# A change to a kernel

A Trainium2 kernel in Tile. Each change is traced through the code before it is run; then its result is given, and at the end why.

## The reference

~~~python
import math
import jax, jax.numpy as jnp
from jax import lax
import numpy as np
D_MODEL = 1024
BATCH = 1
SEQ = 1024
DEPTH = 2
N_A_LAYERS = max(1, DEPTH // 2)
N_B_LAYERS = DEPTH - N_A_LAYERS
A_HEADS = D_MODEL // 128
A_HEAD_DIM = 64
A_V_DIM = 2 * A_HEAD_DIM
A_QK_WIDTH = A_HEADS * 2 * A_HEAD_DIM
A_V_WIDTH = A_HEADS * A_V_DIM
LAMBDA_INIT_BASE = 0.8
LAMBDA_INIT_AMP = 0.6
LAMBDA_INIT_RATE = 0.3
ROPE_THETA = 500000.0
ROT_DIM = A_HEAD_DIM // 4
B_HEADS = D_MODEL // 64
B_HEAD_DIM = 64
B_WIDTH = B_HEADS * B_HEAD_DIM
D_FF = -(-8 * D_MODEL // (3 * 256)) * 256
Q_BLOCK = 128
EPS = 1e-6
kernel_name = 'yoco_diff_stickbreaking_trunk'
def rms_norm(x, g):
    x32 = x.astype(jnp.float32)
    y = x32 * lax.rsqrt(jnp.mean(x32 * x32, axis=-1, keepdims=True) + EPS)
    return (y * g.astype(jnp.float32)).astype(x.dtype)
def rope_tables(seq):
    pos = jnp.arange(seq, dtype=jnp.float32)
    inv_freq = ROPE_THETA ** (-jnp.arange(0, ROT_DIM, 2, dtype=jnp.float32) / ROT_DIM)
    ang = pos[:, None] * inv_freq[None, :]
    return jnp.cos(ang), jnp.sin(ang)
def apply_partial_rope(t, cos, sin):
    half = ROT_DIM // 2
    t1 = t[..., :half].astype(jnp.float32)
    t2 = t[..., half:ROT_DIM].astype(jnp.float32)
    r1 = t1 * cos - t2 * sin
    r2 = t2 * cos + t1 * sin
    return jnp.concatenate([r1.astype(t.dtype), r2.astype(t.dtype), t[..., ROT_DIM:]], axis=-1)
def to_blocks(t):
    b, h, s, d = t.shape
    return t.reshape(b, h, s // Q_BLOCK, Q_BLOCK, d).transpose(2, 0, 1, 3, 4)
def from_blocks(o):
    nb, b, h, qb, d = o.shape
    return o.transpose(1, 0, 3, 2, 4).reshape(b, nb * qb, h, d)
def diff_attention(h, w_qkv, w_o, lq1, lk1, lq2, lk2, subln_g, lambda_init, cos, sin):
    b, s, _ = h.shape
    qkv = h @ w_qkv
    q, k, v = jnp.split(qkv, [A_QK_WIDTH, 2 * A_QK_WIDTH], axis=-1)
    q = q.reshape(b, s, 2 * A_HEADS, A_HEAD_DIM).transpose(0, 2, 1, 3)
    k = k.reshape(b, s, 2 * A_HEADS, A_HEAD_DIM).transpose(0, 2, 1, 3)
    v = v.reshape(b, s, A_HEADS, A_V_DIM).transpose(0, 2, 1, 3)
    q = apply_partial_rope(q, cos, sin)
    k = apply_partial_rope(k, cos, sin)
    f32 = jnp.float32
    lam = (jnp.exp(jnp.sum(lq1.astype(f32) * lk1.astype(f32)))
           - jnp.exp(jnp.sum(lq2.astype(f32) * lk2.astype(f32))) + lambda_init)
    scale = A_HEAD_DIM ** -0.5
    kpos = jnp.arange(s)
    n_blocks = s // Q_BLOCK
    def block(args):
        qb, start = args
        sc = jnp.einsum('bhqd,bhkd->bhqk', qb, k).astype(f32) * scale
        qpos = start + jnp.arange(Q_BLOCK)
        mask = kpos[None, :] <= qpos[:, None]
        p = jax.nn.softmax(jnp.where(mask, sc, -jnp.inf), axis=-1)
        p = p.reshape(b, A_HEADS, 2, Q_BLOCK, s)
        a = p[:, :, 0] - lam * p[:, :, 1]
        return jnp.einsum('bhqk,bhkd->bhqd', a.astype(v.dtype), v)
    o = lax.map(block, (to_blocks(q), jnp.arange(n_blocks) * Q_BLOCK))
    o = from_blocks(o)
    o = rms_norm(o, subln_g) * (1.0 - lambda_init)
    return o.reshape(b, s, A_V_WIDTH).astype(h.dtype) @ w_o
def stick_breaking_attention(h, w_q, w_o, k, v):
    b, s, _ = h.shape
    q = (h @ w_q).reshape(b, s, B_HEADS, B_HEAD_DIM).transpose(0, 2, 1, 3)
    f32 = jnp.float32
    scale = B_HEAD_DIM ** -0.5
    kpos = jnp.arange(s)
    n_blocks = s // Q_BLOCK
    def block(args):
        qb, start = args
        z = jnp.einsum('bhqd,bhkd->bhqk', qb, k).astype(f32) * scale
        qpos = start + jnp.arange(Q_BLOCK)
        mask = kpos[None, :] < qpos[:, None]
        log_beta = jax.nn.log_sigmoid(z)
        log_1m = jnp.where(mask, jax.nn.log_sigmoid(-z), 0.0)
        between = lax.cumsum(log_1m, axis=3, reverse=True) - log_1m
        a = jnp.where(mask, jnp.exp(log_beta + between), 0.0)
        return jnp.einsum('bhqk,bhkd->bhqd', a.astype(v.dtype), v)
    o = lax.map(block, (to_blocks(q), jnp.arange(n_blocks) * Q_BLOCK))
    o = from_blocks(o).reshape(b, s, B_WIDTH)
    return o @ w_o
def swiglu(h, w_gate_up, w_down):
    gate, up = jnp.split(h @ w_gate_up, 2, axis=-1)
    return (jax.nn.silu(gate) * up) @ w_down
def setup_inputs(seed: int = 0) -> dict:
    key = jax.random.key(seed)
    ks = jax.random.split(key, 24)
    f32 = jnp.float32
    def w(k, shape, fan_in):
        return jax.random.normal(k, shape, f32) * (fan_in ** -0.5)
    def gain(k, shape):
        return 1.0 + 0.02 * jax.random.normal(k, shape, f32)
    return {
        'x': jax.random.normal(ks[0], (BATCH, SEQ, D_MODEL), f32),
        'a_w_qkv': w(ks[1], (N_A_LAYERS, D_MODEL, 2 * A_QK_WIDTH + A_V_WIDTH), D_MODEL),
        'a_w_o': w(ks[2], (N_A_LAYERS, A_V_WIDTH, D_MODEL), A_V_WIDTH),
        'a_lambda_q1': 0.1 * jax.random.normal(ks[3], (N_A_LAYERS, A_HEAD_DIM), f32),
        'a_lambda_k1': 0.1 * jax.random.normal(ks[4], (N_A_LAYERS, A_HEAD_DIM), f32),
        'a_lambda_q2': 0.1 * jax.random.normal(ks[5], (N_A_LAYERS, A_HEAD_DIM), f32),
        'a_lambda_k2': 0.1 * jax.random.normal(ks[6], (N_A_LAYERS, A_HEAD_DIM), f32),
        'a_subln_g': gain(ks[7], (N_A_LAYERS, A_V_DIM)),
        'kv_norm_g': gain(ks[8], (D_MODEL,)),
        'kv_w': w(ks[9], (D_MODEL, 2 * B_WIDTH), D_MODEL),
        'b_w_q': w(ks[10], (N_B_LAYERS, D_MODEL, B_WIDTH), D_MODEL),
        'b_w_o': w(ks[11], (N_B_LAYERS, B_WIDTH, D_MODEL), B_WIDTH),
        'mix_pre_g': gain(ks[12], (DEPTH, D_MODEL)),
        'mix_post_g': gain(ks[13], (DEPTH, D_MODEL)),
        'ffn_pre_g': gain(ks[14], (DEPTH, D_MODEL)),
        'ffn_post_g': gain(ks[15], (DEPTH, D_MODEL)),
        'ffn_w_gate_up': w(ks[16], (DEPTH, D_MODEL, 2 * D_FF), D_MODEL),
        'ffn_w_down': w(ks[17], (DEPTH, D_FF, D_MODEL), D_FF),
    }
def reference(x, a_w_qkv, a_w_o, a_lambda_q1, a_lambda_k1, a_lambda_q2, a_lambda_k2,
              a_subln_g, kv_norm_g, kv_w, b_w_q, b_w_o, mix_pre_g, mix_post_g,
              ffn_pre_g, ffn_post_g, ffn_w_gate_up, ffn_w_down):
    b, s, _ = x.shape
    cos, sin = rope_tables(s)
    shared_k = None
    shared_v = None
    for layer in range(DEPTH):
        h = rms_norm(x, mix_pre_g[layer])
        if layer < N_A_LAYERS:
            lambda_init = LAMBDA_INIT_BASE - LAMBDA_INIT_AMP * math.exp(-LAMBDA_INIT_RATE * layer)
            m = diff_attention(h, a_w_qkv[layer], a_w_o[layer],
                               a_lambda_q1[layer], a_lambda_k1[layer],
                               a_lambda_q2[layer], a_lambda_k2[layer],
                               a_subln_g[layer], lambda_init, cos, sin)
        else:
            if shared_k is None:
                kv = rms_norm(x, kv_norm_g) @ kv_w
                kk, vv = jnp.split(kv, 2, axis=-1)
                shared_k = kk.reshape(b, s, B_HEADS, B_HEAD_DIM).transpose(0, 2, 1, 3)
                shared_v = vv.reshape(b, s, B_HEADS, B_HEAD_DIM).transpose(0, 2, 1, 3)
            j = layer - N_A_LAYERS
            m = stick_breaking_attention(h, b_w_q[j], b_w_o[j], shared_k, shared_v)
        x = x + rms_norm(m, mix_post_g[layer])
        f = swiglu(rms_norm(x, ffn_pre_g[layer]), ffn_w_gate_up[layer], ffn_w_down[layer])
        x = x + rms_norm(f, ffn_post_g[layer])
    return x
_drawn_inputs = setup_inputs
def setup_inputs(seed=0):
    import zlib
    import numpy as np
    out = dict(_drawn_inputs(seed))
    spreads = {}
    factors = {'a_lambda_q2': 200.0, 'a_subln_g': 2.766, 'kv_norm_g': 98.169, 'ffn_post_g': 3.449}
    for name, (base, spread) in spreads.items():
        noise = np.random.default_rng([zlib.crc32(name.encode()), seed]).standard_normal(out[name].shape)
        drawn = base * np.exp(spread * noise) if base else spread * noise
        out[name] = __import__('jax').numpy.asarray(drawn.astype(out[name].dtype))
    for name, factor in factors.items():
        out[name] = (out[name] * factor).astype(out[name].dtype)
    return out
~~~

## The kernel

This version passes the check below. Parts that the changes do not touch are left out, as marked.

~~~python
import math
from collections import deque
from contextlib import ExitStack
import concourse.bass as bass
import concourse.tile as tile
from concourse import mybir
from concourse.masks import make_identity
from concourse._compat import with_exitstack
F32 = mybir.dt.float32
F32R = mybir.dt.float32r
BF16 = mybir.dt.bfloat16
AF = mybir.ActivationFunctionType
ALU = mybir.AluOpType
PSUM = bass.MemoryType.PSUM
DRAM = bass.MemoryType.DRAM
P = 128
T = 1024
D = 1024
NB = T // P
NC = D // P
EPS = 1e-6
A_HEADS = 8
B_PAIRS = 8
ROT = 16
NX = 6
D_FF = 2816
NF = D_FF // P
NEG = -1e30
LAMBDA_INIT = 0.8 - 0.6 * math.exp(-0.3 * 0)
PASSES = ((0, 0), (1, 0), (0, 1))
MORD = (3, 5, 4, 2, 6, 7, 1)
DORD = (2, 5, 3, 4, 7, 6, 1)
D_GROUPS = ((0, 1, 2, 3, 4), (5, 6, 7, 8))
ND = 18
NE = 3
OPT_JOINT = [(7,), (0, 7), (0, 6, 7), (0, 1, 7), tuple(range(8)), (0, 5, 6, 7)]
OPT_GROUPS = [[2] * 9 + [4], [2] * 8 + [3, 3], [2] * 7 + [4, 4], [2] * 8 + [1, 2, 3], [1] + [2] * 9 + [3], [2] * 11]
OPT_WO = [[[3], [4], [5], [6, 7]], [[3], [4], [5], [6], [7]], [[3], [4], [5, 6], [7]], [[3, 4], [5], [6, 7]]]
OPT_PA0 = [[[0], [1], [2], [3]], [[0], [1], [2, 3]], [[0, 1], [2, 3]], [[0, 1], [2], [3]]]
PLAN = {
    "d.fgfA": -1, "d.fgfB": -1, "d.fgwA": -6.5, "d.fgwB": -1.5, "d.hidfA": 4.5, "d.hidfB": 0.5, "d.hidwA": 1.5,
    "d.hidwB": 2, "d.hidx": -4.5, "o.jointB": 1, "o.woA": 2, "o.woB": 3, "p.accA": 15, "p.accB": 1, "p.dnA": 16,
    "p.dnB": 27, "p.fillA": -16, "p.fillB": -44, "p.guA": 31, "p.guB": 20, "p.keepA": -37, "p.keepB": -44,
    "p.load_oA": -24, "p.load_oB": -24, "p.mulA": 12, "p.mulB": 19, "p.siluA": 25, "p.siluB": 46,
    "p.split0": -3, "p.splitA": 38, "p.splitb": 45, "p.splitd": 51, "p.splitg": 53, "p.splitu": 41,
    "p.splitw": 44, "p.storexfA": 26, "p.storexfB": 19, "p.storexwA": 36, "p.storexwB": 22, "p.tailA": -10,
    "p.tailB": -12, "p.tranA": 19, "p.tranB": 16, "p.tranfA": 16, "p.tranfB": 8,
}
def plan(k, d):
    return PLAN.get(k, d)
class Ev:
    def __init__(self, n=1):
        self.n, self.t, self.wait = n, 0.0, []
class Slots:
    def __init__(self, tiles=()):
        self.free = [(0.0, x) for x in tiles]
        self.wait = []
class Slot:
    def __init__(self, home, tile_):
        self.home, self.t = home, tile_
class Thread:
    def __init__(self, gen, prio, t, name):
        self.gen, self.prio, self.t, self.name = gen, prio, t, name
        self.seq, self.eng, self.r = 0, None, 0.0
class Weaver:
    LAT = dict(pe=0.2, act=0.17, dve=0.2, pool=0.16, sp=0.0)
    TICK, WARM = 10.24 / 3, 3060
    def __init__(self):
        self.clk = {e: 0.0 for e in self.LAT}
        self.pend = {e: [] for e in self.LAT}
        self.ready = deque()
        self.cur = None
        self.n = 0
        self.blocked = {}
        self.log = False
        self.tick, self.cols, self.warm = 0, 0, False
    def spawn(self, gen, prio, name=""):
        t = self.cur.t if self.cur else 0.0
        th = Thread(gen, prio, t, name)
        self.ready.append((th, None))
    def set(self, ev):
        ev.n -= 1
        ev.t = max(ev.t, self.cur.t)
        if ev.n == 0:
            for th in ev.wait:
                th.t, th.eng = max(th.t, ev.t), None
                self.blocked.pop(th, None)
                self.ready.append((th, None))
            ev.wait = []
    def put(self, *slots):
        for s in slots:
            home = s.home
            home.free.append((self.cur.t, s.t))
            self.serve(home)
    def give(self, home, tiles):
        for x in tiles:
            home.free.append((self.cur.t, x))
        while home.wait and home.free:
            if not self.serve(home):
                break
    def lend(self, src, dst, n, cut, book):
        for _ in range(n):
            s = yield ("acq", (src,))
            parts = cut(s.t)
            book.append((s, dst, parts))
            self.give(dst, parts)
    def unlend(self, book):
        for s, dst, parts in book:
            keep = [(t, x) for t, x in dst.free if not any(x is y for y in parts)]
            assert len(keep) == len(dst.free) - len(parts)
            dst.free = keep
            if s is not None:
                self.put(s)
    def take(self, th, homes):
        best = None
        for h in homes:
            for k, (t, x) in enumerate(h.free):
                if best is None or t < best[0]:
                    best = (t, h, k)
        if best is None:
            return None
        t, h, k = best
        x = h.free.pop(k)[1]
        if t > th.t:
            th.t, th.eng = t, None
        return Slot(h, x)
    def serve(self, home):
        home.wait = [w for w in home.wait if w[2][0]]
        if not home.wait or not home.free:
            return False
        k = min(range(len(home.wait)), key=lambda i: (home.wait[i][0].prio, home.wait[i][1]))
        th, _, live, homes = home.wait.pop(k)
        live[0] = False
        s = self.take(th, homes)
        self.blocked.pop(th, None)
        self.ready.append((th, s))
        return True
    def step(self, th, val):
        self.cur = th
        while True:
            try:
                req = th.gen.send(val)
            except StopIteration:
                return
            val = None
            if isinstance(req, Ev):
                if req.n <= 0:
                    if req.t > th.t:
                        th.t, th.eng = req.t, None
                    continue
                req.wait.append(th)
                self.blocked[th] = "event"
                return
            kind = req[0]
            if kind == "acq":
                val = self.take(th, req[1])
                if val is not None:
                    continue
                live = [True]
                self.n += 1
                for h in req[1]:
                    h.wait.append((th, self.n, live, req[1]))
                self.blocked[th] = "slot:" + ",".join(getattr(h, "nm", "?") for h in req[1])
                return
            if kind == "delay":
                th.t += req[1]
                continue
            self.n += 1
            th.seq = self.n
            t = th.t
            if req[0] == "pe" and th.eng == "pe":
                t -= self.LAT["pe"]
            th.r = t
            th.eng = None
            self.pend[req[0]].append((th, req[1]))
            return
    def pe_time(self, start, cost):
        cols, counted = cost
        k = int(start / self.TICK)
        if k != self.tick:
            self.warm = k == self.tick + 1 and self.cols >= self.WARM
            self.tick, self.cols = k, 0
        self.cols += counted
        return cols / (2372.0 if self.warm else 1200.0)
    def run(self):
        while True:
            while self.ready:
                th, val = self.ready.popleft()
                self.step(th, val)
            best = None
            for e, lst in self.pend.items():
                if not lst:
                    continue
                c = self.clk[e]
                k = min(range(len(lst)), key=lambda i: (max(lst[i][0].r, c), lst[i][0].prio, lst[i][0].seq))
                start = max(lst[k][0].r, c)
                if best is None or start < best[0]:
# ... lines 198 to 210 left out
def acq(*homes):
    return ("acq", homes)
def delay(t):
    return ("delay", t)
def PE(k, n=512):
    return ("pe", (k * n, k * n))
def PT(k):
    return ("pe", (k * 256, k * 128))
def ACT(n, extra=0):
    return ("act", (0.833 * n + 52 + 93 * extra) / 1e3)
def DVE(n, rate=1.04):
    return ("dve", (rate * n + 70) / 1e3)
def POOL(n, rate=0.86):
    return ("pool", (rate * n + 150) / 1e3)
def SP(x=0.62):
    return ("sp", x)
class InOrder:
    def __init__(self, tc, eng):
        self._tc, self._eng = tc, eng
    def __getattr__(self, name):
        f = getattr(self._eng, name)
        tc = self._tc
        def g(*a, **k):
            return tc.keep_in_program_order(f(*a, **k))
        return g
# ... lines 236 to 242 left out
):
    nc = tc.nc
    W = Weaver()
# ... lines 246 to 248 left out
    cpool = ctx.enter_context(tc.tile_pool(name="consts", bufs=1))
    psp = ctx.enter_context(tc.tile_pool(name="psum", bufs=1, space=PSUM))
    drp = ctx.enter_context(tc.tile_pool(name="scratch", bufs=1, space=DRAM))
    def tiles(pl, n, shape, dt, name):
        return [pl.tile(shape, dt, name=f"{name}{i}") for i in range(n)]
    ident = cpool.tile([P, P], F32, name="ident")
    make_identity(nc, ident)
    nhalf = cpool.tile([P, 4], F32, name="nhalf")
    pool.memset(nhalf, -0.5)
    small = Slots(tiles(cpool, 31, [P, 8], F32, "sm"))
    gA = cpool.tile([P, NC], F32, name="gA")
    rsA = cpool.tile([P, NB], F32, name="rsA")
    gB = cpool.tile([P, 2 * NC], F32, name="gB")
    rpool = ctx.enter_context(tc.tile_pool(name="edge", bufs=1, side="right"))
    rpool.tile([P, 24], F32, name="edge")
# ... lines 264 to 271 left out
    xd = [[drp.tile([P, D], F32, name=f"x{j}_{m}") for m in range(NB)] for j in range(3)]
    oA = drp.tile([D, T], F32, name="oA")
    oB = drp.tile([D, T], F32, name="oB")
    actd = {f: drp.tile([P, T], F32, name=f"act{f}") for f in range(ND, NF)}
    opd = [{i: drp.tile([P, 512], F32, name=f"op{p}_{i}") for i in DORD} for p in range(ND // 2)]
    S_half, S_trx, S_rx = Slots(), Slots(), Slots()
    def halves(t):
        return [t[:, :512], t[:, 512:]]
    def whole(t):
        return [t]
    def f32(ap):
        return ap.bitcast(F32)
    class Ref:
        def __init__(self, slots, n):
            self.slots, self.n = slots, n
        def done(self):
            self.n -= 1
            if self.n == 0:
                W.put(*(self.slots() if callable(self.slots) else self.slots))
    jobs = []
    class Job:
        def __init__(self, srcs, gain=None, home=None, after=None, name=""):
            self.srcs, self.gain, self.home, self.after, self.name = srcs, gain, home, after, name
            self.ev, self.h, self.l = Ev(), None, None
            jobs.append(self)
    class QuadJob:
        def __init__(self, srcs, name):
            self.srcs, self.name, self.after = srcs, name, None
            self.ev, self.t = {i: Ev() for i in MORD}, {}
            jobs.append(self)
    class Pre:
        def __init__(self, src, view, gain=None, name=""):
            self.src, self.view, self.gain, self.name = src, view, gain, name
            self.d = drp.tile([P, 2048], F32, name="pre" + name)
            self.ev = Ev(2)
    class LoadJob:
        def __init__(self, pre, home=None, after=None, name=""):
            self.pre, self.home, self.after, self.name = pre, home, after, name
            self.ev, self.h, self.l = Ev(), None, None
            jobs.append(self)
    class QuarterJob:
        def __init__(self, src, ready, uses):
            self.src, self.ready, self.n, self.name, self.after = src, ready, uses, "", None
            self.ev, self.t = Ev(), None
            jobs.append(self)
        def used(self):
            self.n -= 1
            if self.n == 0:
                W.put(self.t)
    class OpJob:
        def __init__(self, parts, op, name, began):
            self.parts, self.op, self.name, self.began, self.after = parts, op, name, began, None
            self.ev, self.t = Ev(), None
            jobs.append(self)
# ... lines 326 to 328 left out
        for ev in ready:
# ... lines 330 to 341 left out
            def store(x, cs):
                yield SP(1.0)
                sp.dma_start(out=job.d[:, cs], in_=x.t)
                yield delay(2.4)
                W.put(x)
                W.set(job.ev)
# ... lines 348 to 431 left out
            def one(i, t):
                for j in {6: (3,), 7: (4,), 1: (2, 4, 6)}.get(i, ()):
                    yield job.ev[j]
                src = terms[i][0]
                if len(terms[i]) == 4:
                    yield DVE(512)
                    dve.tensor_tensor(src, terms[i][1], terms[i][2], op=terms[i][3])
                yield from split(i, t, src)
# ... lines 440 to 445 left out
        def quarter(k_, job):
            yield delay(2.4)
            W.set(job.ev)
            yield turn[k_]
            W.set(turn[k_ + 1])
        def operand(k_, job):
            yield turn[k_]
            t = yield acq(S_w)
            sc = None
            if len(job.parts) == 2:
                sc = yield acq(S_raw)
            W.set(turn[k_ + 1])
            W.set(job.began)
            for x in job.parts:
                yield x.ev
            src = f32(job.parts[0].t.t)
            if sc is not None:
                yield DVE(512)
                dve.tensor_tensor(sc.t[:, :512], src, f32(job.parts[1].t.t), op=job.op)
                for x in job.parts:
                    x.used()
                src = sc.t[:, :512]
            hi, lo = t.t[:, :512], t.t[:, 512:]
            yield ACT(512)
            act.copy(hi, src)
            yield POOL(512, 2.2)
            pool.tensor_tensor(lo, src, f32(hi), op=ALU.subtract)
            if sc is not None:
                W.put(sc)
            else:
                job.parts[0].used()
            job.t = t
            W.set(job.ev)
        def load(k_, job):
            yield turn[k_]
            home = job.home if job.home is not None else S_w
            sh = yield acq(home)
            sl = yield acq(home)
            W.set(turn[k_ + 1])
            yield job.pre.ev
            for x, cs in ((sh, slice(0, 1024)), (sl, slice(1024, 2048))):
                yield SP(1.0)
                sp.dma_start(out=f32(x.t), in_=job.pre.d[:, cs])
            yield delay(2.6)
            job.h, job.l = sh, sl
            W.set(job.ev)
        for k, job in enumerate(jobs):
            W.cur.prio = -2 if k > 3 else 3
            if isinstance(job, QuarterJob):
                yield job.ready
                job.t = yield acq(S_q)
                yield SP(0.8)
                sp.dma_start(out=f32(job.t.t), in_=job.src)
                W.spawn(quarter(k, job), -2, "quarter")
                continue
            if isinstance(job, OpJob):
                W.spawn(operand(k, job), plan("p.splitd", 20), "op" + job.name)
                continue
            if isinstance(job, LoadJob):
                if job.after is not None:
                    yield job.after
                W.spawn(load(k, job), -2, "load" + job.name)
                continue
            if isinstance(job, QuadJob):
                rr = []
                for src in job.srcs:
                    raw = yield acq(S_raw, S_rx)
                    yield SP(1.0)
                    sp.dma_start(out=cview(raw.t)[0], in_=src.rearrange("(c p) n -> p c n", p=P))
                    rr.append(raw)
                rr.append((yield acq(S_raw, S_rx)))
                yield delay(2.6)
                W.spawn(quad(k, job, *rr), plan("p.splitg", 20), "quad" + job.name)
                yield delay(-2.6)
                continue
            if job.after is not None:
                yield job.after
            raw = yield acq(S_raw)
            n = 0
            for src, view in job.srcs:
                yield SP(1.0 if len(job.srcs) == 1 else 0.5)
                dst, n = view(raw.t)
                sp.dma_start(out=dst, in_=src)
            yield delay(2.6)
            W.spawn(split(k, job, raw, n), plan("p.split" + job.name[0], 20) if k > 3 else -3, "split" + job.name)
            yield delay(-2.6)
    def cview(t):
        return t.rearrange("p (c n) -> p c n", c=NC), 1024
    def col_pre(src, gain, name):
        pres.append(Pre(src.rearrange("(c p) n -> p c n", p=P), lambda t: cview(t)[0], gain, name))
        return pres[-1]
    def row_pre(src, name):
        pres.append(Pre(src, lambda t: t, None, name))
        return pres[-1]
    def row_job(src, home=None, after=None, name=""):
        return Job([(src, lambda t: (t, 1024))], home=home, after=after, name=name)
    def rsq(ss, w, inv_n):
        yield DVE(w)
        dve.tensor_scalar(ss, ss, inv_n, EPS, op0=ALU.mult, op1=ALU.add)
        yield ("pool", 0.31 + 0.165 * w)
        pool.tensor_tensor(ss, ss, nhalf[:, :w], op=ALU.pow)
    class Hid:
        def __init__(self):
            self.tiles = [None, None]
            self.ev = [Ev() for _ in range(NB)]
            self.got = [Ev(), Ev()]
        def grab(self, th):
            s = []
            for _ in range(4):
                s.append((yield acq(S_h)))
            self.tiles[th] = s
            W.set(self.got[th])
        def ap(self, th, hl, c, lo=0, n=512):
            return self.tiles[th][hl * 2 + c // 4].t[:, c % 4, lo:lo + n]
        def put(self, th):
            W.put(*self.tiles[th])
    class QuadHid:
        def __init__(self):
            self.ev = [Ev() for _ in range(NB)]
            self.got = [Ev(), Ev()]
            self.op, self.e, self.e_ev, self.own = {}, None, Ev(), {}
            self.op_ev = {i: Ev() for i in MORD}
        def grab(self, th):
            s = []
            for _ in range(4):
                s.append((yield acq(S_h)))
            a, b = ((3, 5), (4, 2))[th]
            self.op[a], self.op[b] = (s[0].t, s[1].t), (s[2].t, s[3].t)
            self.own[a], self.own[b] = s[:2], s[2:]
            yield self.e_ev
            W.set(self.got[th])
        def ready(self):
            for th, ii in ((0, (3, 5)), (1, (4, 2))):
                for m in range(4):
                    yield self.ev[th * 4 + m]
                for i in ii:
                    W.set(self.op_ev[i])
        def combine(self, own):
            for m in range(NB):
                yield self.ev[m]
            def flat(x):
                return x.rearrange("p a b -> p (a b)")
            for k, (i, src) in enumerate(((6, self.e[2]), (7, self.e[1]), (1, self.e[0]))):
                hi, lo = own[2 * k], own[2 * k + 1]
                for q in range(2):
                    cs = slice(q * 1024, q * 1024 + 1024)
                    yield ACT(1024)
                    act.copy(flat(hi)[:, cs], flat(src)[:, cs])
                    yield DVE(1024)
                    dve.tensor_tensor(flat(lo)[:, cs], flat(src)[:, cs], f32(flat(hi)[:, cs]), op=ALU.subtract)
                self.op[i] = (hi, lo)
                W.set(self.op_ev[i])
    def to_quad(nm, v, hid, m, done):
        th, off = m // 4, (m % 4) * P
        yield hid.got[th]
        ev = [Ev(), Ev()]
        left = Ev(2 if th == 0 else 5)
        cs = slice(off, off + P)
        s1, s7, s6 = (x[:, :, cs] for x in hid.e)
        def part(dst, src, psum=True):
            dh, dl = (x[:, :, cs] for x in dst)
            yield ACT(512)
            act.copy(dh, src)
            yield DVE(512)
            dve.tensor_tensor(dl, src, f32(dh), op=ALU.subtract)
        def low(bk, e):
            a = bk.t.rearrange("p (j t) -> p j t", j=4)
            yield ACT(512)
            act.copy(s7 if e else s1, a)
            W.set(ev[e])
            if e == 0:
                yield from part(hid.op[3], a)
                W.put(bk)
            else:
                W.put(bk)
                yield ev[0]
                yield DVE(512)
                dve.tensor_tensor(s6, s1, s7, op=ALU.add)
                yield from part(hid.op[5], s6)
            W.set(left)
        def high(bk, e):
            a = bk.t.rearrange("p (j t) -> p j t", j=4)
            if e == 0:
                yield ACT(512)
                act.copy(s6, a)
                W.put(bk)
                W.set(ev[0])
                W.set(left)
                return
            yield from part(hid.op[4], a)
            W.set(left)
            yield ev[0]
            sc = yield acq(S_trx, S_tr)
            sv = sc.t[:, :512].rearrange("p (j t) -> p j t", j=4)
            yield DVE(512)
            dve.tensor_tensor(sv, a, s6, op=ALU.add)
            def second():
                yield from part(hid.op[2], sv)
                W.put(sc)
                W.set(left)
            W.spawn(second(), W.cur.prio, f"hid{m}")
            yield DVE(512)
            dve.tensor_tensor(s7, s7, a, op=ALU.subtract)
            yield POOL(512, 2.2)
            pool.tensor_tensor(s6, s6, s1, op=ALU.subtract)
            W.set(left)
            yield DVE(512)
            dve.tensor_tensor(s1, a, s1, op=ALU.add)
            W.put(bk)
            W.set(left)
        for cg in range(2):
            bk = yield acq(B_tp, B_pv)
            yield PT(4)
            for j in range(4):
                c = cg * 4 + j
                pe.transpose(bk.t[:, j * P:(j + 1) * P], v[:, c * P:(c + 1) * P], ident)
            W.spawn((high if th else low)(bk, cg), W.cur.prio + plan("d.hid" + nm, 0), f"hid{m}")
        done()
        yield left
        W.set(hid.ev[m])
    def to_hid(nm, v, hid, m, done):
        th, off = m // 4, (m % 4) * P
        yield hid.got[th]
        left = Ev(2)
        def evac(cg, bk):
            tpv = bk.t.rearrange("p (j t) -> p j t", j=4)
            dh = hid.tiles[th][cg].t[:, :, off:off + P]
            dl = hid.tiles[th][2 + cg].t[:, :, off:off + P]
            yield ACT(512)
            act.copy(dh, tpv)
            yield DVE(512)
            dve.tensor_tensor(dl, tpv, f32(dh), op=ALU.subtract)
            W.put(bk)
            W.set(left)
        for cg in range(2):
            bk = yield acq(B_tp, B_pv)
            yield PT(4)
            for j in range(4):
                c = cg * 4 + j
                pe.transpose(bk.t[:, j * P:(j + 1) * P], v[:, c * P:(c + 1) * P], ident)
            W.spawn(evac(cg, bk), W.cur.prio + plan("d.hid" + nm, 0), f"hid{m}")
        done()
        yield left
        W.set(hid.ev[m])
    def transition(nm, m, parts, put_f, u, xsrc, gpost, gpre, xdst, hid, junk, done):
        xt = yield acq(S_trx, S_tr)
        yield SP(1.5)
        sp.dma_start(out=xt.t, in_=xsrc)
        ss = yield acq(small)
        own = yield acq(S_trx, S_tr)
        fg = own.t
        k = len(parts)
        w = 1024 // k
        read, scaled = Ev(2 * k), Ev(k)
        def scale(j, f, f_ev):
            yield f_ev
            yield DVE(w)
            dve.tensor_tensor(fg[:, j * w:(j + 1) * w], f, gpost[:, j * w:(j + 1) * w], op=ALU.mult)
            W.set(scaled)
            W.set(read)
        def free():
            yield read
            put_f()
        W.spawn(free(), W.cur.prio, "free")
        for j, (f, f_ev) in enumerate(parts):
            W.spawn(scale(j, f, f_ev), W.cur.prio + plan("d.fg" + nm, 0), f"fg{m}")
        for j, (f, f_ev) in enumerate(parts):
            yield f_ev
            yield ACT(w, 1.44)
            act.activation(junk[:, :w], f, AF.Square, accum_out=ss.t[:, j:j + 1])
            W.set(read)
        if k == 2:
            yield DVE(1)
            dve.tensor_tensor(ss.t[:, 0:1], ss.t[:, 0:1], ss.t[:, 1:2], op=ALU.add)
        yield from rsq(ss.t[:, 0:1], 1, 1.0 / D)
        yield scaled
        cut = 2 if hid is None else 1
        w = 1024 // cut
        use = Ref([xt], cut if hid is None else 2)
        def store(cs):
            yield SP(1.5)
            sp.dma_start(out=xdst[:, cs], in_=xt.t[:, cs])
            yield delay(2.0)
            use.done()
        for j in range(cut):
            cs = slice(j * w, (j + 1) * w)
            yield DVE(w + 58)
            dve.scalar_tensor_tensor(xt.t[:, cs], fg[:, cs], ss.t[:, 0:1], xt.t[:, cs], op0=ALU.mult, op1=ALU.add)
            W.spawn(store(cs), plan("p.storex" + nm, 0), "store")
        if u is not None:
            W.put(own)
            own = None
        if hid is None:
            W.put(ss)
            done()
            return
        if u is None:
            u = own.t
        yield ACT(1024, 1.44)
        act.activation(junk, xt.t, AF.Square, accum_out=ss.t[:, 0:1])
        yield from rsq(ss.t[:, 0:1], 1, 1.0 / D)
        if gpre is None:
            yield DVE(1024, 0.6)
            dve.tensor_scalar(u, xt.t, ss.t[:, 0:1], None, op0=ALU.mult)
        else:
            yield DVE(1024 + 58)
            dve.scalar_tensor_tensor(u, xt.t, ss.t[:, 0:1], gpre, op0=ALU.mult, op1=ALU.mult)
        use.done()
        W.put(ss)
        def fin():
            if own is not None:
                W.put(own)
            done()
        yield from (to_quad if isinstance(hid, QuadHid) else to_hid)(nm, u, hid, m, fin)
    hA, hFA, hB, hFB = Hid(), QuadHid(), Hid(), QuadHid()
    phase_done = {k: Ev() for k in ("A", "woA", "ffnA", "B", "woB", "ffnB")}
    proj_done = {k: Ev() for k in ("A", "B")}
    left_done = {k: Ev() for k in ("A", "B")}
# ... lines 764 to 766 left out
    def phase_pool(name, side="left"):
        g = tc.tile_pool(name=name, bufs=1, side=side, reuse_waits="tile")
        return g, g.__enter__()
    def load_bcast(t, g, ev):
        yield SP(1.5)
        sp.dma_start(out=t, in_=g.partition_broadcast(P))
        yield delay(2.2)
        W.set(ev)
# ... lines 775 to 795 left out
    def bank_split(bk, dh, dl, n, scale=None, prio=None, lo=0):
        yield ACT(n, 0)
        if scale is None:
            act.copy(dh, bk)
            yield DVE(n)
            dve.tensor_tensor(dl, bk, f32(dh), op=ALU.subtract)
        else:
            act.activation(dh, bk, AF.Copy, scale=scale)
            yield DVE(n)
            dve.scalar_tensor_tensor(dl, bk, scale, f32(dh), op0=ALU.mult, op1=ALU.subtract)
    def stack(home, lo_src, hi_src, out_):
        for s in range(2):
            X = yield acq(home)
            own, oth = slice(s * 64, s * 64 + 64), slice((1 - s) * 64, (1 - s) * 64 + 64)
            for dst, src in ((X.t[own], lo_src), (X.t[oth], hi_src)):
                yield SP()
                sp.dma_start(out=f32(dst), in_=f32(src[own]))
            out_(s, X)
        yield delay(2.4)
    def score_mms(bk, X, Y, L, i, w, last=True):
        q0 = (i % 4) * P
        pe.matmul(bk[:, :w], X.t[:, q0:q0 + P], Y.t[:, :w], start=True, stop=False)
        pe.matmul(bk[:, :w], X.t[:, q0:q0 + P], L.t[:, :w], start=False, stop=last)
    def put_chunk(o, c, src, scale):
        oh, ol = o.t
        yield ACT(128, 1 if scale is not None else 0)
        if scale is None:
            act.copy(oh[:, c], src)
        else:
            act.activation(oh[:, c], src, AF.Copy, scale=scale)
        yield DVE(128)
        if scale is None:
            dve.tensor_tensor(ol[:, c], src, f32(oh[:, c]), op=ALU.subtract)
        else:
            dve.scalar_tensor_tensor(ol[:, c], src, scale, f32(oh[:, c]), op0=ALU.mult, op1=ALU.subtract)
    def pair_view(t):
        v = t.rearrange("p a b -> p (a b)").rearrange("p (h c n) -> p h c n", h=2, c=NC)
        return v[:, 0], v[:, 1]
    class Early:
        def __init__(self):
            self.sl = [None] * NB
            self.got = [Ev() for _ in range(NX)]
            self.ev7 = [Ev() for _ in range(NX)]
            self.put7 = [Ev() for _ in range(NX)]
            self.ev = [Ev() for _ in range(NB)]
            self.own = [None] * NB
# ... lines 842 to 874 left out
    def load_gA():
        with nc.allow_non_contiguous_dma(reason="gain columns"):
            yield SP()
            sp.dma_start(out=gA, in_=mix_pre_g[0].rearrange("(c p) -> p c", p=P))
        yield delay(2.0)
        W.set(gA_ev)
# ... lines 881 to 888 left out
                    def view(t, s=s):
                        return t[:, :768].rearrange("p (c n) -> p c n", c=2)[:, :, s * P:(s + 1) * P], 768
# ... lines 891 to 893 left out
    def phase_A():
# ... lines 895 to 900 left out
        S_at = Slots(tiles(pl, 4, [P, 512], F32R, "at"))
# ... lines 902 to 906 left out
        def borrow():
            yield first_done
            yield from W.lend(S_tr, S_half, 5, halves, book)
        W.spawn(borrow(), 16, "borrow")
        mask = pl.tile([P, 512], F32, name="maskA")
        rc = pl.tile([P, NB, ROT], F32, name="rc")
        rs = pl.tile([P, NB, ROT], F32, name="rs")
        sc8 = pl.tile([P, 32], F32, name="sc8")
# ... lines 915 to 953 left out
            def __init__(self):
                self.X = [[None, None], [None, None]]
                self.Y = [[None, None], [None, None]]
                self.L = [[None, None], [None, None]]
                self.v = [None, None]
                self.xy_ev = [Ev(), Ev()]
                self.v_ev = [Ev(4), Ev(4)]
                self.n, self.nx, self.nv = [0, 0], [[0, 0], [0, 0]], 0
            def use(self, s, i):
                self.n[s] += 1
                self.nx[s][i // 4] += 1
                if self.nx[s][i // 4] == 4:
                    W.put(self.X[s][i // 4])
                if self.n[s] == 8:
                    W.put(*self.Y[s], *self.L[s])
                if sum(self.n) == 16 and self is heads[-1]:
                    W.set(s_done)
# ... lines 971 to 990 left out
        def nview(s):
            return s.t.rearrange("p (b g d) -> p b g d", b=2, g=4)
# ... lines 993 to 1002 left out
            def evac(bk, dh, dl):
                yield from bank_split(bk.t, dh, dl, 512)
                W.put(bk)
                W.set(left)
# ... lines 1007 to 1020 left out
            def setx(s, X):
                hd.X[s][th] = X
            def sety(s, Y):
                hd.Y[s][th] = Y
# ... lines 1025 to 1027 left out
            def setl(s, L):
                hd.L[s][th] = L
# ... lines 1030 to 1258 left out
    def out_proj_jobs(wo, st, pre=None):
        st.home, st.pool_ev, st.ehome, st.e_ev = Slots(), Ev(), Slots(), Ev()
        st.l_ev, st.S_o, st.early_left = Ev(), Slots(), Ev(5)
        def job(c, name, **kw):
            if pre is not None:
                return LoadJob(pre[c], name=f"{name}{c}", **kw)
            return row_job(wo[c * P:(c + 1) * P], name=f"{name}{c}", **kw)
        st.jobs = [job(c, "wo") for c in range(4)]
        st.early = st.jobs + [job(c, "we", home=st.ehome, after=st.e_ev) for c in range(4, NC)]
        st.jobs = st.jobs + [job(c, "wo", home=st.home, after=st.pool_ev) for c in range(4, NC)]
    def wo_mms(bk, st_jobs, o, ch, c, first, last):
        for k, (ah, wh) in enumerate(PASSES):
            wt = (st_jobs[c].h, st_jobs[c].l)[wh].t
            pe.matmul(bk.t, o.t[ah][:, c], wt[:, ch * 512:(ch + 1) * 512],
                      start=(first and k == 0), stop=(last and k == 2))
# ... lines 1274 to 1320 left out
                def keep(m=m, bks=bks, kept=kept):
                    raw = yield acq(S_raw)
                    for ch in range(2):
                        yield ACT(512)
                        act.copy(raw.t[:, ch * 512:(ch + 1) * 512], bks[ch].t)
                        W.put(bks[ch])
                    st.part[m] = raw
                    W.set(kept)
# ... lines 1329 to 1334 left out
    def phase_wo(nm, st, before, osrc, xsrc, xdst, g_post, g_pre, hid, early):
# ... lines 1336 to 1340 left out
        gpost = plL.tile([P, D], F32, name="gpost")
        gpre = plL.tile([P, D], F32, name="gpre")
# ... lines 1343 to 1346 left out
        yield phase_done[before]
        hid.gE, plE = phase_pool("e" + nm, "right")
        hid.e = tiles(plE, 3, [P, 4, 512], F32, "e")
        W.set(hid.e_ev)
        g, pl = phase_pool("wo" + nm, "right")
        W.give(st.home, tiles(pl, 8, [P, 1024], F32R, "wx"))
        W.give(S_trx, tiles(pl, 1, [P, 1024], F32, "trx"))
        junk = pl.tile([P, 1024], BF16, name="junk")
# ... lines 1355 to 1373 left out
        W.spawn(load_o(), plan("p.load_o" + nm, 5), "load_o")
        W.spawn(hid.grab(0), 0)
        W.spawn(hid.grab(1), 0)
        left = Ev(NB)
        def tran(m, f_ev, parts, put):
            yield gev
            yield from transition("w" + nm, m, [(f, f_ev) for f in parts], put, None, xsrc[m], gpost, gpre, xdst[m], hid, junk,
                                  lambda: W.set(left))
        def tran_early(m):
            yield st.f_ev[m]
            pt = st.part[m]
            if isinstance(pt, list):
                yield from tran(m, st.f_ev[m], [b.t for b in pt], lambda: W.put(*pt))
            else:
                yield from tran(m, st.f_ev[m], [pt.t], lambda: W.put(pt))
# ... lines 1389 to 1426 left out
    def groups_of():
        gs, f = [], 0
        for n in OPT_GROUPS[0]:
            gs.append(list(range(f, f + n)))
            f += n
        return gs
    def ffn_jobs(layer, st):
# ... lines 1434 to 1437 left out
        st.wd = [drp.tile([P, D], F32, name=f"wd{layer}_{f}") for f in range(ND)]
# ... lines 1439 to 1455 left out
    def phase_ffn(nm, st, before, hin, xsrc, xdst, g_post, hout):
# ... lines 1457 to 1466 left out
        def opener():
# ... lines 1468 to 1485 left out
            stv["gpost"] = pl.tile([P, D], F32, name="gpostf")
            stv["junk"] = pl.tile([P, 1024], BF16, name="junkf")
# ... lines 1488 to 1498 left out
        def lend_raw(book):
            for i in MORD:
                yield hin.op_ev[i]
            yield from W.lend(S_tr, S_rx, 3, whole, book)
        def scratch():
            W.spawn(lend_q(), -20, "lendq")
            W.spawn(move_weights(), 60, "movew")
            for i, x in ((6, hin.e[2]), (7, hin.e[1]), (1, hin.e[0])):
                yield hin.op_ev[i]
                v = x.rearrange("p a b -> p (a b)")
                W.give(S_sg, [v[:, k * 512:(k + 1) * 512] for k in range(4)])
        def move_weights():
            for f in range(ND):
                yield SP(1.0)
                sp.dma_start(out=st.wd[f], in_=st.wd_src[f])
                yield delay(6.0)
                W.set(st.wd_ev[f])
                yield delay(6.0)
        def lend_q():
            def cut(t):
                return [t[:, k] for k in range(4)]
            def flat(t):
                v = t.rearrange("p a b -> p (a b)")
                return [v[:, :1024], v[:, 1024:]]
            for home, n, c in ((S_q, 3, cut), (S_ax, 1, flat), (S_q, 3, cut), (S_ax, 1, flat)):
                yield from W.lend(S_h, home, n, c, book)
# ... lines 1525 to 1527 left out
            def store_op(p, i, x, done):
                yield SP(0.8)
                sp.dma_start(out=opd[p][i], in_=x)
                yield delay(2.2)
                done()
                W.set(op_stored[p, i])
                W.set(all_stored)
# ... lines 1535 to 1551 left out
            def store(f, th, t):
                yield SP(0.8)
                sp.dma_start(out=actd[f][:, th * 512:(th + 1) * 512], in_=t.t)
                yield delay(2.2)
                W.put(t)
                W.set(stored[f])
                W.set(all_stored)
            def gated(f, th, g, u):
                yield ACT(512)
                act.activation(g.t, g.t, AF.Silu)
                yield DVE(512)
                dve.tensor_tensor(g.t, g.t, u.t, op=ALU.mult)
                W.put(u)
                if f >= ND:
                    W.spawn(store(f, th, g), plan("p.storexf" + nm, 0) if f < NF - 2 else -15, "storea")
                else:
                    gt[f, th] = g
                    W.set(pair_ev[f // 2])
# ... lines 1570 to 1627 left out
            def fin(f, ah, al):
                yield ACT(1024)
                act.copy(ah.t, f32(al.t))
                yield DVE(1024)
                dve.tensor_tensor(al.t, f32(al.t), f32(ah.t), op=ALU.subtract)
                a_sl[f] = (ah, al)
                W.set(a_ev[f])
            def fin_op(k, t):
                yield ACT(512)
                act.copy(t.t[:, :512], f32(t.t[:, 512:]))
                yield DVE(512)
                dve.tensor_tensor(t.t[:, 512:], f32(t.t[:, 512:]), f32(t.t[:, :512]), op=ALU.subtract)
                op_t[k] = t
                W.set(op_ev[k])
# ... lines 1642 to 1705 left out
            def give_back():
                yield evac_done
                W.unlend(book)
                if hout is not None:
                    W.spawn(hout.grab(0), 0)
                    W.spawn(hout.grab(1), 0)
# ... lines 1712 to 1738 left out
                        def add(bk, av, e):
                            yield evac_done
                            yield DVE(512)
                            dve.tensor_tensor(av, bk.t, av, op=ALU.add)
                            W.put(bk)
                            W.set(e)
# ... lines 1745 to 1752 left out
    def load_gB():
        with nc.allow_non_contiguous_dma(reason="gain columns"):
            yield SP()
            sp.dma_start(out=gB[:, :NC], in_=kv_norm_g.rearrange("(c p) -> p c", p=P))
            yield SP()
            sp.dma_start(out=gB[:, NC:], in_=mix_pre_g[1].rearrange("(c p) -> p c", p=P))
        yield delay(2.0)
        W.set(gB_ev)
    def jobs_B():
        for p in range(B_PAIRS):
            cs = slice(p * P, (p + 1) * P)
            cv = slice(D + p * P, D + (p + 1) * P)
            gq, gk = (lambda: (gB_ev, gB[:, NC:])), (lambda: (gB_ev, gB[:, :NC]))
            row = [col_pre(b_w_q[0][:, cs], gq, f"bq{p}"), col_pre(kv_w[:, cs], gk, f"bk{p}"),
                   col_pre(kv_w[:, cv], gk, f"bv{p}")]
            jobsB.append([LoadJob(x, name=x.name) for x in row])
    def phase_B():
# ... lines 1770 to 1773 left out
        def opener():
# ... lines 1775 to 1785 left out
            zero = cst["zero"] = pl.tile([P, 32], F32, name="zeroB")
            eye = cst["eye"] = pl.tile([P, P], BF16, name="eyeB")
            neg = cst["neg"] = pl.tile([P, P], BF16, name="negB")
# ... lines 1789 to 1804 left out
        def borrow():
            yield from W.lend(S_tr, S_half, 5, halves, book)
            yield from W.lend(S_raw, S_R, 1, whole, book)
        W.spawn(opener(), 12, "openB")
        class Pair:
            def __init__(self):
                self.X = [[None, None], [None, None]]
                self.Y = [[None, None], [None, None]]
                self.L = [[None, None], [None, None]]
                self.v = [[None, None], [None, None]]
                self.x_ev = [Ev(), Ev()]
                self.y_ev = [Ev(), Ev()]
                self.v_ev = [Ev(2), Ev(2)]
                self.n = [0, 0]
            def use(self, s):
                self.n[s] += 1
                if self.n[s] == 4:
                    W.put(self.X[s][0])
                if self.n[s] == 8:
                    W.put(self.X[s][1], *self.Y[s], *self.L[s])
                if sum(self.n) == 16 and self is pairs[-1]:
                    W.set(s_done)
        pairs = [Pair() for _ in range(B_PAIRS)]
        def qside(p, th, bk):
            pr = pairs[p]
            qh = yield acq(S_st)
            ql = yield acq(S_st)
            yield from bank_split(bk.t, qh.t, ql.t, 512, scale=0.125)
            W.put(bk)
            def setx(s, X):
                pr.X[s][th] = X
            yield from stack(S_xy, qh.t, ql.t, setx)
            W.put(qh, ql)
            W.set(pr.x_ev[th])
# ... lines 1839 to 1844 left out
            def sety(s, Y):
                pr.Y[s][th] = Y
            def setl(s, L):
                pr.L[s][th] = L
# ... lines 1849 to 1911 left out
        def qblock(p, s, i, res, ev, started):
# ... lines 1913 to 1922 left out
            R = yield acq(S_R)
# ... lines 1924 to 2058 left out
    def warm_up():
        z = yield acq(S_w)
        bk = yield acq(B_pv)
        yield DVE(256)
        dve.memset(f32(z.t[:, :256]), 0.0)
        for _ in range(19):
            yield PE(1, 256)
            pe.matmul(bk.t[:, :256], z.t[:, :P], z.t[:, :256], start=True, stop=True)
        W.put(z, bk)
    def main():
# ... lines 2069 to 2073 left out
        W.spawn(phase_A(), -77, "A")
        W.spawn(phase_wo("A", sA, "A", oA, x_in, xd[0], mix_post_g[0], ffn_pre_g[0], hFA, eA), 49, "woA")
        W.spawn(load_early(eA, "A", oA, lambda m: [oA_ev[h][m // 4] for h in range(7)], sA), -47, "earlyA")
        W.spawn(wo_early("A", sA, eA), 75, "earlyMM")
        W.spawn(wo_early("B", sB, eB), 81, "earlyMM")
        W.spawn(phase_ffn("A", fA, "woA", hFA, xd[0], xd[1], ffn_post_g[0], hB), 26, "ffnA")
        W.spawn(pre_weights([hFA.op_ev[i] for i in MORD]), 60, "pre")
        W.spawn(phase_B(), 1, "B")
        W.spawn(phase_wo("B", sB, "B", oB, xd[1], xd[2], mix_post_g[1], ffn_pre_g[1], hFB, eB), -5, "woB")
        W.spawn(load_early(eB, "B", oB, lambda m: [oB_ev[p][m // 2] for p in range(7)], sB), -41, "earlyB")
        W.spawn(phase_ffn("B", fB, "woB", hFB, xd[2], out_f, ffn_post_g[1], None), -80, "ffnB")
        return
        yield
    W.spawn(main(), -16, "main")
    W.run()
_INS = ['x', 'a_w_qkv', 'a_w_o', 'a_lambda_q1', 'a_lambda_k1', 'a_lambda_q2', 'a_lambda_k2',
        'a_subln_g', 'kv_norm_g', 'kv_w', 'b_w_q', 'b_w_o', 'mix_pre_g', 'mix_post_g',
        'ffn_pre_g', 'ffn_post_g', 'ffn_w_gate_up', 'ffn_w_down']
def rope_consts():
    import numpy as np
    f = np.float32
    pos = np.arange(T, dtype=f)
    inv = (f(500000.0) ** (-np.arange(0, ROT, 2, dtype=f) / f(ROT))).astype(f)
    ang = (pos[:, None] * inv[None, :]).astype(f)
    c, s = np.cos(ang).astype(f), np.sin(ang).astype(f)
    c = np.concatenate([c, c], axis=1).reshape(NB, P, ROT).transpose(1, 0, 2)
    s = np.concatenate([-s, s], axis=1).reshape(NB, P, ROT).transpose(1, 0, 2)
    return np.ascontiguousarray(c), np.ascontiguousarray(s)
def kernel(**inputs):
# ... lines 2103 to 2109 left out
    for name, a in data:
        arrays[f"in_{name}_dram"] = a
        args.append(nc.dram_tensor(f"in_{name}_dram", a.shape, mybir.dt.from_np(a.dtype),
                                   kind="ExternalInput").ap())
    args.append(nc.dram_tensor("out_0_dram", (1, T, D), F32, kind="ExternalOutput").ap())
# ... lines 2115 to 2119 left out
~~~

## The check

Each version is built for the chip and then run in the instruction-level simulator with its race detector on. The run must end, and the outputs must be finite and agree with the reference within bounds. A version can fail by a data race, a semaphore race, a deadlock, NaN or inf, wrong values, a read of memory that it has not written, or a refusal by the build. The simulator fills memory that was never written with NaN and refuses most reads of bytes that still belong to an earlier tile. Tile gives a tile its slot at its first write; tiles of one tag take their slots in the order in which the code first writes them, while other ready work may be reordered; a deadlock over slots is found when the kernel is built.

## Change 1, to the kernel above

~~~diff
--- before.py
+++ after.py
@@ -39,7 +39,7 @@
 OPT_PA0 = [[[0], [1], [2], [3]], [[0], [1], [2, 3]], [[0, 1], [2, 3]], [[0, 1], [2], [3]]]
 PLAN = {
     "d.fgfA": -1, "d.fgfB": -1, "d.fgwA": -6.5, "d.fgwB": -1.5, "d.hidfA": 4.5, "d.hidfB": 0.5, "d.hidwA": 1.5,
-    "d.hidwB": 2, "d.hidx": -4.5, "o.jointB": 1, "o.woA": 2, "o.woB": 3, "p.accA": 15, "p.accB": 1, "p.dnA": 16,
+    "d.hidwB": 2, "d.hidx": -4.5, "o.jointB": 1, "o.woA": 1, "o.woB": 1, "p.accA": 15, "p.accB": 1, "p.dnA": 16,
     "p.dnB": 27, "p.fillA": -16, "p.fillB": -44, "p.guA": 31, "p.guB": 20, "p.keepA": -37, "p.keepB": -44,
     "p.load_oA": -24, "p.load_oB": -24, "p.mulA": 12, "p.mulB": 19, "p.siluA": 25, "p.siluB": 46,
     "p.split0": -3, "p.splitA": 38, "p.splitb": 45, "p.splitd": 51, "p.splitg": 53, "p.splitu": 41,
~~~

### Trace

1. The diff has one hunk, in `PLAN`: `"o.woA"` goes from 2 to 1 and `"o.woB"` from 3 to 1. No tile shape, pool, tag, bank, semaphore or DMA is rewritten. The keys share their name with `OPT_WO`; the line that indexes it is left out (`wo_early`, `phase_wo` and `tail` are partly or wholly left out).

2. Index range. `OPT_WO` has four entries, 0 to 3, and 1 is valid. Entry 2 is `[[3], [4], [5, 6], [7]]`, entry 3 is `[[3, 4], [5], [6, 7]]`, entry 1 is `[[3], [4], [5], [6], [7]]`. If the values index this list, A goes from four groups to five and B from three groups to five. No value becomes fractional, so no list index turns into a float.

3. Coverage. Does any index fall out or repeat? Entry 2 flattened is 3,4,5,6,7; entry 3 gives 3,4,5,6,7; entry 1 gives 3,4,5,6,7. The members and their order are the same, and only the splits differ. Each chunk that was accumulated or loaded before still appears once.

4. Event counts. `st.early_left = Ev(5)` is a fixed count. Could it count groups, so that a different group number leaves it unset? With A at four groups and B at three, the same constant 5 served both in the version that passes. A count of groups would have been 4 and 3, so the constant matches the five members 3..7 or something unrelated to the grouping. Under entry 1 there are five members and also five groups, so both readings give 5. The count holds.

5. Accumulation. `wo_mms` sets `start=(first and k == 0)` and `stop=(last and k == 2)` and writes `bk.t` over 512 columns. The Trainium skill (PSUM page) says that a first matmul clears the bits of its whole bank and quadrants, so two open groups in one bank would lose sums. Here each `bk` is a slot taken whole through the weaver and 512 fp32 fill the bank exactly, so a second group cannot share it. If the groups are of chunks, `first` and `last` come from unseen lines that already handle one-element groups: entry 2 has `[3]`, `[4]` and `[7]`, and entry 3 has `[5]`.

6. Slot pressure. Do more groups hold more banks or raw tiles at once? A merged group such as `[3, 4]` or `[6, 7]` requires its members together; single-member groups ask for less at a time. `keep` takes one `S_raw` tile, copies two halves, and puts each bank straight after its copy. The number of kept `m` tiles is not set in printed lines by `OPT_WO`. No extra simultaneous demand follows from the printed lines.

7. Order of instructions. The weaver runs at build time, and `W.run` picks by start time, priority and sequence, so a new grouping shifts the emitted order. Does a shifted order permit a read before its write? Consumers yield on events (`yield job.ev`, `yield st.f_ev[m]`, `yield hid.got[th]`) before emission, and `W.put` follows the last emitted user. Each emitted order is thus a legal sequential program, and Tile derives the semaphores from it. DRAM scratch such as `oA` and `xd` is made of Tile tiles too, so its accesses are tracked.

8. Could the shift leave a weaver thread blocked on slots? Priorities are unchanged, and `out_proj_jobs` still makes early jobs for c 0..3 and 4..7. `phase_wo` opens its right-side pools after `yield phase_done[before]`, an event rather than a time, and `e` opens before `wo`. Pool closing lines are left out, so a stack order tied to time cannot be excluded, though nothing printed ties one to the grouping.

9. Space and legality. No tile is added and no width changes; engines and operands of every printed instruction are as before. Names introduced: none.

10. Values. Splitting into singles may alter fp32 addition grouping only if the groups are partial sums; the effect would be rounding, far below a tolerance-level change.

11. Weighing. The riskiest point is a slot wait in the build-time weaver under the altered order; step 6 closes the demand side, since single groups need no more at once, and `early_left = Ev(5)` agrees with five members. No certain fault appears on the printed lines. The forecast is that the version should pass, with a deadlock as the leading alternative.

Verdict before the run: it passes the check (chance of passing: 85 in 100).

### Result

The version gave wrong values.

~~~text
output 0 (1, 1024, 1024): relative error 4.302e-01 (under 2e-2 is asked for); farthest at (0, 870, 319): 9.236554145812988 for -22.044578552246094
~~~

## Trying a fix

The message reports wrong values, relative error 4.302e-01, farthest at row 870, which lies in block 6 (rows 768 to 895). In `to_quad`, `cs` depends on `m % 4`, so blocks 2 and 6 share the columns of `hid.e`. `low` for block 2 stores `s1`, `s7` and their sum `s6`; `high` for block 6 overwrites `s6` and combines with `s1` and `s7`. Only `hid.got[th]` is awaited, never `hid.ev[m - 4]`. If block 6 is emitted first, Tile faithfully orders the wrong program, with no race to report. The `"o.woA"` and `"o.woB"` lines likely let single groups overtake; their reader is left out. A repair must order each upper block after its lower partner. Waiting before the transposes holds no bank and covers all four pairs in both layers.

~~~diff
--- before.py
+++ after.py
@@ -600,4 +600,6 @@
         yield hid.got[th]
         ev = [Ev(), Ev()]
+        if th == 1:
+            yield hid.ev[m - 4]
         left = Ev(2 if th == 0 else 5)
         cs = slice(off, off + P)
~~~

`hid.ev[m - 4]` is set after both `low` threads have emitted every use of `s1`, `s7` and `s6`, so `high` then combines finished values. The new risk is a weaver deadlock: a waiting upper block keeps its `own` tile of `S_trx` or `S_tr` while its lower partner still needs two. At least five `S_tr` tiles can be lent, and one `trx` is added, so some room remains. The other risk is a different order assumption in left-out lines. Chance of passing: 77 in 100.

The patched version passed the check.

The pass confirms that a wait on the lower partner is enough for this check; the patched version was not run on a chip. It does not show which pair or layer failed. "If block 6 is emitted first" is too broad: wholly first, it would read `s1` and `s7` unwritten, which the check reports as its own failure, so the report of wrong values points to a partial overlap. The patch cures the fault and keeps both `PLAN` values. It also emits the upper block's transposes only after all of its partner's work, though only the accesses to `hid.e` need that order; a wait inside `high` would hold a bank.

## Why change 1 failed

The rule comes from the code: scratch that two threads reuse needs, where the values depend on it, an order in the program, for example by an event, by a slot handed over or by spawning the later thread after the earlier use, that puts the later use after the earlier one, because Tile keeps the emitted order of its writers and cannot tell which was meant to come first. Before the change, nothing in the printed lines but the weaver's timing kept each lower block ahead of its upper partner. A chip would be harmed too, since the program itself encodes the wrong order (not run).

The trace in hindsight. Step 7 went wrong. It listed `yield hid.got[th]` among the events that protect consumers and concluded that "Each emitted order is thus a legal sequential program". That event is set by `grab`, once the tiles are taken and `e_ev` is set, and says nothing about the data of block m-4.

No step opened `to_quad` to ask which event makes an upper block follow its lower partner; the printed lines hold none. The kernel that passes has the same lines, and only its emission order protected them.

Step 10 is false as well: a new order can change operands, not just rounding. Step 11 took a slot wait for the riskiest point and forecast a pass, with deadlock as the leading alternative; both were wrong, because the shared scratch had not been looked at. The printed lines show the hazard, though not that this particular regrouping would trigger it.

To carry over. When a change alters only the emission order of a build-time scheduler, list each scratch region that two threads share, such as `hid.e` at `m % 4`, and look for what makes the later user follow the earlier user's writes and reads where the values need that order: for example an event, a chain of events, a slot put back and taken again, or a thread spawned after the earlier use. An event that says only that the tiles were grabbed does not give that order.
